# A change to a kernel

A Trainium2 kernel in raw Bass. Each change is traced through the code before it is run; then its result is given, and at the end why.

## The inputs

From the reference program:

~~~python
D_MODEL = 1024
BATCH = 1
SEQ = 256
DEPTH = 2
PLE_DIM = 256
N_MIXERS = 2
D_FF = 2816
FFN_HALF = 0.5
MLA_HEADS = 16
MLA_Q_RANK = 512
MLA_KV_RANK = 256
MLA_NOPE = 64
MLA_ROPE = 32
MLA_V = 64
ROPE_THETA = 10000.0
FOX_HEADS = 16
FOX_HEAD_DIM = 64
Q_BLOCK = 128
EPS = 1e-6
N_MLA_LAYERS = (DEPTH + N_MIXERS - 1) // N_MIXERS
N_FOX_LAYERS = DEPTH // N_MIXERS
DEPTH_2 = 1
BRANCH_W = D_MODEL // 2
POOL_WINDOWS = (2, 4, 8, 16)
N_POOL_GROUPS = len(POOL_WINDOWS)
POOL_GROUP_W = BRANCH_W // N_POOL_GROUPS
DILATED_GROUPS = ((128, 1), (512, 4), (2048, 16))
N_ATT_GROUPS = len(DILATED_GROUPS)
HEAD_DIM = 64
HEADS_PER_GROUP = BRANCH_W // HEAD_DIM
N_ATT_HEADS = N_ATT_GROUPS * HEADS_PER_GROUP
QKV_W = N_ATT_HEADS * HEAD_DIM
NUM_BUCKETS = 32
MAX_DISTANCE = 1024
IN_W = 2 * BRANCH_W + 3 * QKV_W + BRANCH_W + 2 * D_MODEL
RMS_EPS = 1e-6
NEG_INF = -1e30
_drawn_inputs = setup_inputs
def setup_inputs(seed=0):
    out = dict(first_inputs(seed))
    for name, value in second_inputs(seed + 1).items():
        if name != "x":
            out[name + "_2"] = value
    return out
def setup_inputs(seed=0):
    import zlib
    import numpy as np
    out = dict(_drawn_inputs(seed))
    spreads = {}
    factors = {'mla_g_q_lat': 3.292,
     'mla_g_qn': 3.404,
     'mla_g_kn': 3.43,
     'fox_g_qn': 3.068,
     'fox_g_kn': 2.706,
     'norm_gain_2': 3.971,
     'b_gate_2': 28.701,
     'rel_bias_2': 4.641,
     'pool_scale_2': 3.137}
    for name, (base, spread) in spreads.items():
        noise = np.random.default_rng([zlib.crc32(name.encode()), seed]).standard_normal(out[name].shape)
        drawn = base * np.exp(spread * noise) if base else spread * noise
        out[name] = __import__('jax').numpy.asarray(drawn.astype(out[name].dtype))
    for name, factor in factors.items():
        out[name] = (out[name] * factor).astype(out[name].dtype)
    return out
~~~

## The kernel

This version passes the check below. Parts that the changes do not touch are left out, as marked.

~~~python
from contextlib import ExitStack
import numpy as np
import concourse.bass as bass
from concourse import mybir
F32 = mybir.dt.float32
F32R = mybir.dt.float32r
BF16 = mybir.dt.bfloat16
I32 = mybir.dt.int32
ALU = mybir.AluOpType
ACT = mybir.ActivationFunctionType
AX = mybir.AxisListType.X
P = 128
S = 256
NT = S // P
D = 1024
# ... lines 16 to 19 left out
H = 16
QR, KVR, ROPE, NOPE = 512, 256, 32, 64
DQ = NOPE + ROPE
# ... lines 23 to 27 left out
RING = 4
GC = 2048
# ... lines 30 to 75 left out
PLAN, NGROUPS = plan()
def heads_at():
    before = {"mla": (1, 1, 1, 0), "fox": (0, 0, 0, 3), "b2": (0, 0, 0, 2)}
    return {n: tuple([a + b for a, b in zip(PLAN[n][x], before[n])] for x in (2, 3)) for n in before}
HEADS = heads_at()
TABLE_AT = (2, 4, 6)
S_FILL = 10
OT_READS = tuple(HEADS["mla"][1][b] + H for b in range(4))
# ... lines 84 to 89 stand in the diff
FOX_REST = 7
FOX_BLOCKS = ((0, 0), (1, 1), (1, 0))
FOX_SPLITS = (9, 11, 13, 17)
def fox_fill(n):
    return n + (n > 0)
def fox_group(n):
    return 0 if n == 0 else 1 + 2 * n
# ... lines 97 to 100 left out
def build(nc, I, out):
    with ExitStack() as ctx:
        def sem(name):
            return ctx.enter_context(nc.semaphore(name))
# ... lines 105 to 112 left out
        wh = sb("wh", [P, RING, GC], F32R)
        wl = sb("wl", [P, RING, GC], F32R)
# ... lines 115 to 133 left out
        lrs = sb("lrs", [P, 2, NT])
        kss = sb("kss", [P, NT])
        hss = sb("hss", [P, 4, H])
        hrs = sb("hrs", [P, 4, H])
# ... lines 138 to 163 left out
        qn = x("qn", [P, NT, H * DQ])
# ... lines 165 to 168 left out
        lh = x("lh", [P, 6, S], F32R)
        ll = x("ll", [P, 6, S], F32R)
# ... lines 171 to 173 left out
        sqb = x("sqb", [P, 2, H * DQ], offset=o_l + 12 * 1024)
# ... lines 175 to 241 left out
        acc_t = ctx.enter_context(nc.psum_tensor("acc", [P, NT, 2, 512], F32))
# ... lines 243 to 247 left out
        def acc(q, t):
            return acc_t[:, t, q % 2, :]
# ... lines 250 to 256 left out
        raw_in = [sem(f"raw_in{i}") for i in range(RING)]
# ... lines 258 to 263 left out
        w_used = sem("w_used")
        acc_ready = sem("acc_ready")
        acc_read = [sem(f"acc_read{i}") for i in range(2)]
        m_ready = [sem(f"m_ready{i}") for i in range(4)]
        m_read = [sem(f"m_read{i}") for i in range(4)]
        proj_ready = sem("proj_ready")
        h_added = sem("h_added")
        sq_done = sem("sq_done")
        rstd_done = sem("rstd_done")
        xh_done = sem("xh_done")
        silu_done = sem("silu_done")
        ah_done = sem("ah_done")
        gate_done = sem("gate_done")
# ... lines 277 to 282 stand in the diff
        heads_ready = sem("heads_ready")
        q_rotated = sem("q_rotated")
        max_done = sem("max_done")
        exp_done = sem("exp_done")
        rin_done = sem("rin_done")
        forget_exp = sem("forget_exp")
        forget_in = sem("forget_in")
# ... lines 290 to 312 left out
        def acc_reads(q):
            return 2 * (q // 2) + 2
        def tile_ready(eng, q, t, g, i=0, di=0):
            if t == 0 or g is None:
                eng.wait_ge(acc_ready, q + 1 + di * i)
            else:
                eng.wait_ge(w_used, g + 1 + 2 * di * i)
        def columns(g):
# ... lines 321 to 327 stand in the diff
        def copy_kv(eng, fill, t, n):
            src = acc(fill, t).rearrange("p (h d) -> p h d", d=NOPE + HD)
            dk = kn[:, t, :].rearrange("p (h d) -> p h d", d=DQ)[:, 4 * n:4 * n + 4, 0:NOPE]
            dv = vn[:, t, 4 * n * HD:4 * (n + 1) * HD].rearrange("p (h d) -> p h d", d=HD)
            for dst, part in ((dk, src[:, :, 0:NOPE]), (dv, src[:, :, NOPE:])):
                if eng is nc.scalar:
                    c = nc.scalar.activation(dst, part, ACT.Copy, scale=lrs[:, 1, t:t + 1])
                else:
                    c = nc.vector.tensor_scalar(dst, part, lrs[:, 1, t:t + 1], None, ALU.mult)
            c.then_inc(acc_read[fill % 2], 1)
        @block.sync
        def _(sp):
            def room(g, i=0):
                if g >= RING + 2:
                    sp.wait_ge(lo_done, g - RING - 1 + RING * i)
                elif g >= RING:
                    sp.wait_ge(piece_lo, 4 * (g - RING + 1))
            def fetch(g, parts, i=0):
                room(g, i)
                for dst, src in parts:
                    sp.dma_start(dst, src).then_inc(raw_in[g % RING], 16)
            def tall(g, w, row, col, n=512):
                dst = raw[:, g % RING, 0:4 * n].rearrange("p (k n) -> p k n", k=4)
                src = w[row:row + 512, col:col + n].rearrange("(k p) n -> p k n", p=P)
                fetch(g, [(dst[:, 2 * j:2 * j + 2, :], src[:, 2 * j:2 * j + 2, :]) for j in range(2)])
            def wide(g, w, row, col=0):
                dst = raw[:, g % RING, :].rearrange("p (k n) -> p k n", k=2)
                src = w[row:row + 256, col:col + D].rearrange("(k p) n -> p k n", p=P)
                fetch(g, [(dst[:, j:j + 1, :], src[:, j:j + 1, :]) for j in range(2)])
# ... lines 357 to 360 left out
            def ffn(name, w_in, w_out):
# ... lines 362 to 378 left out
                for c in range(FCH):
                    wide(g0 + 2 * FCH + c, w_out, 256 * c)
            def load_x(t):
                sp.dma_start(h[:, t, :], I["x"][0, t * P:(t + 1) * P, :]).then_inc(x_in[t], 16)
            load_x(0)
            ffn("f0", I["ffn1_w_in"][0], I["ffn1_w_out"][0])
            g = PLAN["mla"][0]
            for k in range(2):
                tall(g + k, I["mla_w_in"][0], 512 * k, QR, LAT - QR)
# ... lines 388 to 396 stand in the diff
            def ple(name, i):
                g = PLAN[name][0]
                for k in range(4):
                    wide(g + k, I["ple_w_gate"][i], 256 * k)
                wide(g + 4, I["ple_w_proj"][i], 0)
            ple("p0", 0)
            ffn("f2", I["ffn1_w_in"][1], I["ffn1_w_out"][1])
            g = PLAN["fox"][0]
            for n, c in enumerate(FOX_CHUNKS):
                for k in range(2):
                    tall(g + fox_group(n) + k, I["fox_w_in"][0], 512 * k, 512 * c)
                if n == 0:
                    dst = raw[:, (g + 2) % RING, 0:DK * H].rearrange("p (k n) -> p k n", k=DK)
                    src = I["fox_w_in"][0][:, 3 * D:3 * D + H].rearrange("(k p) n -> p k n", p=P)
                    fetch(g + 2, [(dst[:, 4 * j:4 * j + 4, :], src[:, 4 * j:4 * j + 4, :]) for j in range(2)])
            for k in range(4):
                wide(g + 13 + k, I["fox_w_o"][0], 256 * k)
# ... lines 414 to 428 left out
        def rows_ready(eng, r, t):
# ... lines 430 to 433 left out
            else:
# ... lines 435 to 437 left out
                eng.wait_ge(acc_read[q % 2], acc_reads(q) - 1 + t)
# ... lines 439 to 451 left out
        def _(pe):
# ... lines 453 to 456 left out
            def wait_group(g, i=0):
                pe.wait_ge(lo_done, g - 1 + RING * i)
            def open_acc(q, i=0):
                if q >= 2:
                    pe.wait_ge(acc_read[q % 2], acc_reads(q - 2) + 2 * i)
            def open_tile(q, t):
                if q >= 2:
                    pe.wait_ge(acc_read[q % 2], acc_reads(q - 2) - 1 + t)
# ... lines 465 to 467 left out
            def products(dst, hi, lo, rhs_h, rhs_l, first, last):
                pe.matmul(dst, hi, rhs_h, start=first, stop=False)
                pe.matmul(dst, hi, rhs_l, start=False, stop=False)
                return pe.matmul(dst, lo, rhs_h, start=False, stop=last)
            def tall_group(g, q, ah_, al_, k0, kts, n, first, last, x_wait=None):
                s = g % RING
                for k in range(kts):
                    if x_wait:
                        for t in range(NT):
                            x_wait(t, k0 + k)
                    for t in range(NT):
                        mm = products(acc(q, t)[:, 0:n], ah_[:, k0 + k, t * P:(t + 1) * P],
                                      al_[:, k0 + k, t * P:(t + 1) * P],
                                      wh[:, s, k * n:(k + 1) * n], wl[:, s, k * n:(k + 1) * n],
                                      first and k == 0, last and k == kts - 1)
                        if last and t == 0 and k == kts - 1:
                            mm.then_inc(acc_ready, 1)
                mm.then_inc(w_used, 1)
            def wide_tile(g, q, t, ah_, al_, k0, first, last, between=None, x_wait=None):
                s = g % RING
                for k in range(2):
# ... lines 489 to 499 left out
                    for n in range(2):
                        r = slice(k * D + n * 512, k * D + (n + 1) * 512)
                        mm = pe.matmul(acc(q + n, t), xb, wh[:, s, r], start=False, stop=en)
                        if en and t == 0:
                            mm.then_inc(acc_ready, 1)
                if t == NT - 1:
                    mm.then_inc(w_used, 1)
            def wide_first(g, q, ah_, al_):
# ... lines 508 to 516 left out
                mm.then_inc(w_used, 1)
            def wide_stage(g0, q, ah_, al_, kts, k_first=0, x_wait=None, between=None, tiled=False):
                if not tiled:
                    open_acc(q)
                    open_acc(q + 1)
                last = kts // 2 - 1
                for t in range(NT):
                    if tiled:
                        open_tile(q, t)
                        open_tile(q + 1, t)
                    for j in range(last + 1):
                        if t == 0:
                            wait_group(g0 + j)
                        wide_tile(g0 + j, q, t, ah_, al_, k_first + 2 * j, j == 0, j == last,
                                  between if t and j == last else None, x_wait)
# ... lines 532 to 550 left out
            def first_fill(name, r, g, q, n=512):
                ready = x_wait(name)
                for t in range(NT):
                    open_tile(q, t)
                    for k in range(DK):
# ... lines 556 to 567 left out
                        if t == 0 and k == DK - 1:
                            mm.then_inc(acc_ready, 1)
                        if t == NT - 1 and k % 4 == 3:
                            mm.then_inc(w_used, 1)
            def ffn(name, nname, r, after, r_after, with_p=None):
# ... lines 573 to 581 left out
                def turn_products(c, i=0):
                    b, q = c % 2, q0 + c
                    pe.wait_ge(acc_read[q % 2], acc_reads(q) + 2 * i)
# ... lines 585 to 627 left out
            def heads(ready):
                base = HEADS["mla"][1]
                sq = PLAN["mla"][1] + S_FILL
                def step(i):
# ... lines 632 to 640 left out
                    if 0 <= i - 1 < H:
# ... lines 642 to 651 left out
                        pe.matmul(sc[:, P:3 * P], identb[:, :], causal[:, :],
                                  start=False, stop=True).then_inc(acc_ready, 1)
                    if 0 <= i - 2 < H:
                        j = i - 2
                        pe.wait_ge(acc_read[(sq + j) % 2], acc_reads(sq + j))
# ... lines 657 to 682 left out
            g, q, f, r = PLAN["mla"]
            first_fill("n1", 1, g, q, LAT - QR)
            def turn_latents(ks, fill):
                pe.wait_ge(acc_read[fill % 2], acc_reads(fill))
                for k in ks:
                    if k % 2 == 0:
                        open_m(k // 2, r[k // 2])
                    for t in range(NT):
                        o = (k % 2) * S + t * P
                        mm = turn(k // 2, slice(o, o + P), lat[:, t, k * P:(k + 1) * P])
                    if k % 2:
                        mm.then_inc(m_ready[k // 2], 1)
            open_acc(q + 1)
            for k in range(2):
                wait_group(g + 2 + k)
# ... lines 698 to 721 stand in the diff
                step(i)
            turn_o()
            wide_stage(g + 10, q + 10 + H, xh, xl, DK, 0, o_wait, turn_h("n2", 2))
            ffn("f1", "n2", 2, "n3", 3, with_p=0)
            def ple(name, nname, r, after, r_after):
                g, q, _, _ = PLAN[name]
                fr = PLAN["f1" if name == "p0" else "f3"][3][2]
# ... lines 729 to 734 left out
                wide_stage(g, q, xh, xl, DK, 0, gate_wait, None, True)
                wait_group(g + 4)
                pe.wait_ge(m_read[2], fr + 1)
                s = (g + 4) % RING
                for t in range(NT):
                    for n in range(2):
# ... lines 741 to 747 left out
                        mm.then_inc(acc_ready if t == 0 else (proj_ready, w_used)[n], 1)
# ... lines 749 to 752 left out
            def even(i):
                if i < PAIRS:
                    fill = q + fox_fill(1 if i < PAIRS // 2 else 4)
                    if i % (PAIRS // 2) == 0:
                        pe.wait_ge(acc_read[fill % 2], acc_reads(fill))
# ... lines 758 to 763 left out
                if 0 <= j < PAIRS:
                    fill = q + fox_fill(2 if j < PAIRS // 2 else 5)
                    if j % (PAIRS // 2) == 0:
                        pe.wait_ge(acc_read[fill % 2], acc_reads(fill))
# ... lines 768 to 814 left out
            for k in range(DK):
                w = slice(k * H, (k + 1) * H)
                mm = pe.matmul(acc(q + 1, 0)[0:H, 0:S], wh[:, s, w], xh[:, k, :], start=k == 0, stop=False)
                if k == DK - 1:
                    mm.then_inc(acc_ready, 1)
                pe.matmul(acc(q + 1, 0)[0:H, 0:S], wh[:, s, w], xl[:, k, :], start=False, stop=False)
                mm = pe.matmul(acc(q + 1, 0)[0:H, 0:S], wl[:, s, w], xh[:, k, :], start=False, stop=k == DK - 1)
            mm.then_inc(w_used, 1)
            for n in range(1, 6):
                fill = q + fox_fill(n)
                open_acc(fill)
                for k in range(2):
                    w = fox_group(n) + k
                    wait_group(g + w)
                    for half in range(2):
                        for j in range(2 * half, 2 * half + 2):
                            for t in range(NT):
# ... lines 832 to 835 left out
                                if t == 0 and k == 1 and j == 3:
                                    mm.then_inc(acc_ready, 1)
                        if half:
                            mm.then_inc(w_used, 1)
                        attend((w, half))
                        if (w, half) == (3, 0):
                            pe.wait_ge(acc_read[(q + 1) % 2], acc_reads(q + 1))
# ... lines 843 to 858 left out
            def o_rows(j, t):
# ... lines 860 to 863 left out
                for n in range(2):
# ... lines 865 to 869 left out
                    if j == DK - 1 and t == 0:
                        mm.then_inc(acc_ready, 1)
                if t == NT - 1 and j % 2:
                    mm.then_inc(w_used, 1)
# ... lines 874 to 890 left out
            def even(i):
                if i < NU:
                    grp, n = UNITS[i]
                    for c in B2_QKV[grp][0:2]:
                        fill = q + B2_FILL[c]
                        pe.wait_ge(acc_read[fill % 2], acc_reads(fill))
# ... lines 897 to 952 left out
            def turn_fill(fill, rows):
# ... lines 954 to 958 left out
                mm.then_inc(acc_ready, 1)
            for c in range(len(B2_CHUNKS)):
# ... lines 961 to 987 left out
                if c == 10:
# ... lines 989 to 996 left out
                    mm.then_inc(acc_ready, 1)
                if c == 11:
                    fill = q + B2_MIX
                    open_acc(fill)
                    pe.wait_ge(acc_read[(q + B2_POOL) % 2], acc_reads(q + B2_POOL))
# ... lines 1002 to 1005 left out
                    mm.then_inc(acc_ready, 1)
                if c == 12:
                    pe.wait_ge(acc_read[(q + B2_MIX) % 2], acc_reads(q + B2_MIX))
# ... lines 1009 to 1012 left out
            wide_stage(g + 32, q + B2_PA, yah, yal, 4, 0,
                       lambda t, k: pe.wait_ge(acc_read[(q + B2_YAT) % 2], acc_reads(q + B2_YAT)) if t + k == 0
# ... lines 1015 to 1018 left out
            wide_stage(g + 34, q + B2_PB, ybh, ybl, 4, 0,
                       lambda t, k: pe.wait_ge(acc_read[(q + B2_YBT) % 2], acc_reads(q + B2_YBT)) if t + k == 0
# ... lines 1021 to 1025 left out
            wide_stage(g + 36, q + B2_OUT, zh, zl, DK, 0, merged_wait, None, True)
        @block.scalar
        def _(act):
            act.dma_start(ident[:, :], I["c_mats"][0]).then_inc(ident_in, 16)
            act.dma_start(gains[:, :], I["gains"]).then_inc(gains_in, 16)
# ... lines 1031 to 1033 left out
            def piece(k):
                w = slice(512 * (k % 4), 512 * (k % 4) + 512)
                act.wait_ge(piece_in[k], 16)
                act.activation(wh[:, k // 4, w], raw[:, k // 4, w], ACT.Copy).then_inc(piece_hi, 1)
            def split(g, i=0):
                s, n = g % RING, columns(g)
                act.wait_ge(raw_in[s], raw_at(g) + 32 * i)
                if g >= RING:
                    act.wait_ge(w_used, g - RING + 1 + RING * i)
                act.activation(wh[:, s, 0:n], raw[:, s, 0:n], ACT.Copy).then_inc(hi_done, 1)
            def split_half(n):
# ... lines 1045 to 1047 left out
                act.wait_ge(w_used, g - RING + 1)
# ... lines 1049 to 1052 left out
            def split_to(n):
                for g in range(done[0], min(n, NGROUPS)):
                    split(g)
                done[0] = max(done[0], min(n, NGROUPS))
# ... lines 1057 to 1085 left out
            def ffn(name, r):
# ... lines 1087 to 1095 left out
                def round_a(c, i=0):
                    b = c % 2
                    act.wait_ge(m_ready[b], f0[b] + c // 2 + 1 + i)
                    act.activation(ah[:, bass.ds(i * 4 + 2 * c, 2), :],
                                   M[:, b, :].rearrange("p (k n) -> p k n", k=2), ACT.Copy).then_inc(ah_done, 1)
# ... lines 1101 to 1129 left out
            act.wait_ge(m_read[3], PLAN["n1"][3][3])
# ... lines 1131 to 1139 left out
            def round_latents(ks):
                for k in ks:
                    act.wait_ge(m_ready[k // 2], f[k // 2] + 1)
                    c = G_QLAT + k
                    act.activation(lh[:, k, :], M[:, k // 2, (k % 2) * S:(k % 2 + 1) * S], ACT.Copy,
                                   scale=gains[:, c:c + 1]).then_inc(lh_done, 1)
            split_to(g + 5)
            round_latents(range(4, 6))
            split_to(g + 6)
            for t in range(NT):
                tile_ready(act, q + 1, t, g + 3)
                act.activation(lat[:, t, 0:QR], acc(q + 1, t), ACT.Square, scale=rstd[:, t:t + 1],
# ... lines 1152 to 1193 stand in the diff
                def step(i):
                    if i < H:
                        tb, tn = i % 2, i // 2
                        act.wait_ge(m_ready[tb], f[tb] + tn + 1)
                        if i >= 2:
                            act.wait_ge(acc_ready, sq + i - 1)
                        act.activation(qkT[0:DQ, i % 2, 0:S], M[0:DQ, tb, 0:S], ACT.Copy,
                                       scale=headg[0:DQ, 0:1]).then_inc(m_read[tb], 1)
                    j = i - 1
                    if 0 <= j < H:
# ... lines 1204 to 1206 left out
                        for t, (a, b) in enumerate(((0, P), (P, 3 * P))):
                            act.activation(probs[:, j % 2, a:b], acc(sq + j, 0)[:, a:b], ACT.Exp,
                                           bias=nmx[:, t, j:j + 1], scale=hrs[:, t, j:j + 1],
                                           accum_out=rs[:, t, j:j + 1]).then_inc(acc_read[(sq + j) % 2], 1)
                return step
            def round_rows(fills):
                for b in range(4):
                    act.wait_ge(m_ready[b], fills[b] + 1)
                    t = b // 2
                    act.activation(xh[:, b % 2::2, t * P:(t + 1) * P], M[:, b, :].rearrange("p (k n) -> p k n", k=4),
                                   ACT.Copy).then_inc(oh_done, 1)
# ... lines 1218 to 1254 left out
            def even(i):
                if i < PAIRS:
                    act.wait_ge(m_ready[0], hf[0] + 2 * i + 1)
                    act.activation(qTf[:, :], M[:, 0, 0:S], ACT.Copy, scale=headg[:, 2:3]).then_inc(m_read[0], 1)
                if i in FOX_TURN:
                    j = FOX_TURN[i]
                    act.wait_ge(m_ready[3], hf[3] + turned_at(i) + 1)
                    act.activation(oh[:, j, :], M[:, 3, 0:S], ACT.Copy).then_inc(oh_done, 1)
            def odd(i):
                j = i - 1
                if 0 <= j < PAIRS:
                    act.wait_ge(m_ready[3], hf[3] + probs_at(j) + 1)
                    act.activation(pTf[:, 1, :], M[:, 3, 0:3 * P], ACT.Copy).then_inc(m_read[3], 1)
# ... lines 1268 to 1279 left out
            for n, c in enumerate(FOX_CHUNKS):
# ... lines 1281 to 1292 left out
                for t in range(NT):
# ... lines 1294 to 1296 left out
                    if c < 4:
                        m = n - n // 3
                        if m >= 2:
                            act.wait_ge(heads_ss, 8 + 2 * (m - 2) + t + 1)
                        act.activation(sqf[:, m % 2, t, :], acc(fill, t), ACT.Square,
                                       scale=scaled(5, t)).then_inc(heads_sq, 1)
# ... lines 1303 to 1305 left out
                    if n == 0:
                        if t == 0:
                            act.wait_ge(acc_read[q % 2], acc_reads(q - 2))
                        act.activation(qf[:, t, 0:512], acc(q, t), ACT.Copy).then_inc(acc_read[q % 2], 1)
# ... lines 1310 to 1319 left out
            def even(i):
                if i < NU:
                    n = 256 if UNITS[i][0] == 0 else 512
                    act.wait_ge(m_ready[0], hf[0] + 2 * i + 1)
                    act.activation(qT2[:, 0:n], M[:, 0, 0:n], ACT.Copy, scale=HD ** -0.5).then_inc(m_read[0], 1)
                if i:
                    act.wait_ge(m_ready[3], hf[3] + i)
                    act.activation(pT2[:, 1, :], M[:, 3, :], ACT.Copy).then_inc(m_read[3], 1)
# ... lines 1328 to 1348 left out
            for c, (what, j) in enumerate(B2_CHUNKS):
                fill = q + B2_FILL[c]
                for k in range(2):
# ... lines 1352 to 1359 left out
                    if k == 1:
                        for t in range(NT):
                            if what in ("q", "v"):
                                tile_ready(act, fill, t, g + w)
                                act.activation(qkv[:, j % 2, 0 if what == "q" else 2, t, :], acc(fill, t),
                                               ACT.Copy, scale=scaledp(t)).then_inc(acc_read[fill % 2], 1)
# ... lines 1366 to 1369 left out
                            elif what == "g":
                                act.wait_ge(acc_read[fill % 2], acc_reads(fill) - 1 + t)
# ... lines 1372 to 1382 left out
                if c == 12:
                    pf = q + B2_YAT
                    for k in range(4):
                        act.wait_ge(acc_ready, pf + 1)
# ... lines 1387 to 1405 left out
        def _(dve):
            done = [2]
            steps = [0]
            def link(ins):
                steps[0] += 1
                ins.then_inc(v_step, 1)
                dve.wait_ge(v_step, steps[0])
# ... lines 1413 to 1417 left out
            def split(g, i=0):
                s, n = g % RING, columns(g)
                dve.wait_ge(hi_done, g - 1 + RING * i)
# ... lines 1421 to 1430 left out
            def split_to(n):
                for g in range(done[0], min(n, NGROUPS)):
                    split(g)
                done[0] = max(done[0], min(n, NGROUPS))
# ... lines 1435 to 1568 left out
            def rest_latents(ks):
                for k in ks:
                    if k % 2 == 0:
                        dve.wait_ge(lh_done, (k - 4) % 6 + 2)
                    c = G_QLAT + k
                    e = dve.scalar_tensor_tensor(ll[:, k, :], M[:, k // 2, (k % 2) * S:(k % 2 + 1) * S],
                                                 gains[:, c:c + 1], lh[:, k, :].bitcast(F32),
                                                 ALU.mult, ALU.subtract)
                    if k % 2:
                        e.then_inc(m_read[k // 2], 1)
            def rotate(eng, x1, x2, table, tmp, ln):
# ... lines 1580 to 1582 left out
                ln(eng.tensor_tensor(x2, tmp[2], tmp[3], ALU.add))
            split_to(g + 5)
            rest_latents(range(4, 6))
# ... lines 1586 to 1588 left out
                dve.tensor_scalar(lat[:, t, 0:QR], acc(q + 1, t), rstd[:, t:t + 1], None, ALU.mult)\
                   .then_inc(acc_read[(q + 1) % 2], 1)
            split_to(g + 7)
            dve.wait_ge(acc_read[q % 2], acc_reads(q))
            for t in range(NT):
                rotate(dve, kpe[:, t, 0:16], kpe[:, t, 16:32], [tab[:, 1, t, c, :] for c in range(4)],
                       [kpr[:, 0, 0:16], kpr[:, 0, 16:32], kpr[:, 1, 0:16], kpr[:, 1, 16:32]], link)
# ... lines 1596 to 1642 stand in the diff
                def step(i):
                    j = i - 1
                    if 0 <= j < H:
                        dve.wait_ge(acc_ready, sq + j + 1)
                        sc = acc(sq + j, 0)
                        mx = mxp[:, j % 2, :]
# ... lines 1649 to 1655 stand in the diff
                        dve.wait_ge(m_ready[tb], f[tb] + tn + 1)
                        if i >= 2:
                            dve.wait_ge(acc_ready, sq + i - 1)
                        dve.wait_ge(m_read[tb], r[tb] + 2 * tn + 1)
                        dve.tensor_scalar(qkT[0:DQ, i % 2, S:2 * S], M[0:DQ, tb, S:2 * S],
                                          headg[0:DQ, 1:2], None, ALU.mult).then_inc(m_read[tb], 1)
                    j = i - 2
                    if 0 <= j < H:
# ... lines 1664 to 1667 left out
                        dve.wait_ge(acc_read[(sq + j) % 2], acc_reads(sq + j))
# ... lines 1669 to 1691 left out
                split_to(done[0] + 1)
                rest(nname, r, 1)
            first = done[0]
            step = heads()
            for i in range(H + 3):
                step(i)
                if 4 <= i < 4 * (g + 14 - first + 1):
# ... lines 1699 to 1704 stand in the diff
            def ple(name, nname, r, after):
                g, q, _, _ = PLAN[name]
                def embed(t, n):
                    fill = q + 2 + n
                    if t == 0:
                        dve.wait_ge(acc_ready, fill + 1)
                    elif n == 0:
                        dve.wait_ge(proj_ready, 1 if name == "p0" else 2)
                    else:
                        dve.wait_ge(w_used, g + 5)
                    dve.wait_ge(acc_read[(q + n) % 2], acc_reads(q + n))
                    cols = slice(512 * n, 512 * n + 512)
                    dve.tensor_tensor(gate[:, t, cols], acc(fill, t), gate[:, t, cols], ALU.mult)\
                       .then_inc(acc_read[fill % 2], 1)
                    dve.wait_ge(acc_read[fill % 2], acc_reads(fill) - 1 + t)
                    e = dve.tensor_tensor(h[:, t, cols], h[:, t, cols], gate[:, t, cols], ALU.add)
# ... lines 1721 to 1740 left out
            def sum_heads(m):
                for t in range(NT):
                    dve.wait_ge(heads_sq, 8 + 2 * m + t + 1)
                    dve.tensor_reduce(hss[:, t, 8 * (m % 2):8 * (m % 2) + 8], heads3(sqf[:, m % 2, t, :], HD),
                                      AX, ALU.add).then_inc(heads_ss, 1)
            def scale_heads(m):
                n = m + m // 2
                fill = q + fox_fill(n)
                if n == 0:
                    dve.wait_ge(acc_read[fill % 2], acc_reads(fill))
                for t in range(NT):
                    dve.wait_ge(heads_rstd, 8 + 2 * m + t + 1)
# ... lines 1753 to 1804 left out
            dve.wait_ge(w_used, g + 3)
# ... lines 1806 to 1852 left out
            def odd(i):
                if i < NU:
                    grp, n = UNITS[i]
                    for lane in range(2):
# ... lines 1857 to 1875 left out
                        dve.tensor_reduce(nv, pv, AX, ALU.max, negate=True).then_inc(max_done, 1)
# ... lines 1877 to 1910 left out
            for c, (what, j) in enumerate(B2_CHUNKS):
# ... lines 1912 to 1940 left out
                if c == 11:
                    pf = q + B2_MIX
                    for t in range(NT):
                        tile_ready(dve, pf, t, None)
                        dve.wait_ge(acc_read[(q + B2_FILL[10]) % 2], acc_reads(q + B2_FILL[10]))
# ... lines 1946 to 1974 left out
            for t in range(NT):
                for n in range(2):
# ... lines 1977 to 1981 left out
                    dve.wait_ge(acc_read[fill % 2], acc_reads(fill) - 1 + t)
# ... lines 1983 to 1999 left out
        def _(pool):
            steps = [0]
            def link(ins):
                steps[0] += 1
                ins.then_inc(p_step, 1)
                pool.wait_ge(p_step, steps[0])
            def inverse_rms(dst, src, n, width, signal):
                link(pool.tensor_scalar(dst, src, 1.0 / width, EPS, ALU.mult, ALU.add))
                pool.tensor_tensor(dst, dst, mhalf[:, 0:n], ALU.pow).then_inc(signal, 1)
# ... lines 2009 to 2012 left out
            link(pool.memset(mhalf[:, :], -0.5))
            pool.wait_ge(piece_in[5], 16)
            pool.dma_start(tri[:, :], I["c_mats"][1]).then_inc(small_in, 16)
            pool.dma_start(causal_f[:, :], I["c_mats"][2]).then_inc(small_in, 16)
            pool.dma_start(onehot[:, :], I["c_onehot"]).then_inc(small_in, 16)
            pool.dma_start(rb[0:32, :], I["rel_bias_2"]).then_inc(small_in, 16)
            for n in range(2):
                pool.dma_start(hraw[HD * n:HD * n + HD, :], I["head_gains"]).then_inc(small_in, 16)
            pool.dma_start(rgain[:, :, :], bass.AP(I["rope_gains"].tensor, 0, [[0, P], [ROPE, 2], [1, ROPE]]))\
               .then_inc(small_in, 16)
            pool.dma_start(bf[:, :], bass.AP(I["fox_b_f"].tensor, 0, [[0, P], [1, H]])).then_inc(small_in, 16)
            pool.dma_start(freq[:, :], bass.AP(I["c_freq"].tensor, 0, [[0, P], [1, 16]])).then_inc(small_in, 16)
            pool.dma_start(posi[:, :], I["pos"]).then_inc(small_in, 16)
            norm(0)
            norm(1)
            for n, (c, width) in enumerate(((1, KVR), (0, QR))):
# ... lines 2029 to 2047 stand in the diff
                    link(e)
                    pool.tensor_tensor(x1, m4[0], m4[1], ALU.subtract)
                    e = pool.tensor_tensor(x2, m4[2], m4[3], ALU.add)
                    if t:
                        e.then_inc(q_rotated, 1)
# ... lines 2053 to 2059 stand in the diff
            pool.dma_start(p_n[:, :, :], I["p"][0, 0].rearrange("(t p) n -> p t n", p=P)).then_inc(p_in, 16)
            for j in range(NRUN):
                pool.dma_start(scratch[:, j, :, :], bass.AP(compact, 128 * j, [[TAB, H8], [0, RUN], [1, 128]]))\
                    .then_inc(table_wide, 16)
            for r in range(2, 6):
                norm(r)
            for c in range(4):
                for t in range(NT):
                    pool.wait_ge(heads_ss, 8 + 2 * c + t + 1)
                    o = hrs[:, t, 8 * (c % 2):8 * (c % 2) + 8]
                    link(pool.tensor_scalar(o, hss[:, t, 8 * (c % 2):8 * (c % 2) + 8], 1.0 / HD, EPS,
                                            ALU.mult, ALU.add))
                    link(pool.tensor_tensor(o, o, mhalf[:, 0:8], ALU.pow))
                    pool.tensor_scalar(o, o, rstd[:, t:t + 1], None, ALU.mult).then_inc(heads_rstd, 1)
# ... lines 2074 to 2080 left out
            pool.wait_ge(m_ready[3], PLAN["n6"][2][3])
            pool.dma_start(p_n[:, :, :], I["p"][1, 0].rearrange("(t p) n -> p t n", p=P)).then_inc(p_in, 16)
# ... lines 2083 to 2086 left out
            pool.dma_start(bass.AP(h_d, 0, [[D, P], [P * D, NT], [1, D]]), h[:, :, :]).then_inc(h_out, 16)
            for t in range(NT):
                for b in range(2):
                    pool.wait_ge(m_ready[2 * t + b], PLAN["n8"][2][2 * t + b] + 1)
            pool.wait_ge(h_out, 16)
            for n in range(2):
                pool.dma_start(h[RUN * n:RUN * n + RUN, :, :],
                               bass.AP(h_d, n * D, [[RES * D, RUN], [2 * D, NT], [1, D]])).then_inc(hp_in, 16)
            pool.dma_start(bands[:, :, :, :], I["c_bands"]).then_inc(b2_small, 16)
            pool.dma_start(wp[:, :, :], I["w_pool_2"][0].rearrange("g c d -> c g d")).then_inc(b2_small, 16)
# ... lines 2097 to 2128 left out
            pool.dma_start(fg[:, :], bass.AP(I["final_gain_2"].tensor, 0, [[0, P], [1, D]])).then_inc(fg_in, 16)
# ... lines 2130 to 2141 left out
            pool.wait_ge(acc_read[fill % 2], acc_reads(fill))
# ... lines 2143 to 2176 left out
def kernel(**inputs):
# ... lines 2178 to 2192 left out
    feed, I = {}, {}
    for name, a in arrays.items():
        feed[f"in_{name}_dram"] = a
        I[name] = nc.dram_tensor(f"in_{name}_dram", a.shape, mybir.dt.from_np(a.dtype), kind="ExternalInput").ap()
# ... lines 2197 to 2200 left out
~~~

## The check

Each version is built for the chip and then run in the instruction-level simulator with its race detector on. The run must end, and the outputs must be finite and agree with the reference within bounds. A version can fail by a data race, a semaphore race, a deadlock, NaN or inf, wrong values, a read of memory that it has not written, or a refusal by the build. The simulator fills memory that was never written with NaN and refuses most reads of bytes that still belong to an earlier tile.

## Change 1, to the kernel above

~~~diff
--- before.py
+++ after.py
@@ -84,6 +84,8 @@
 OT_FILLS = tuple(HEADS["mla"][0][b] + (H // 2, H // 2, H, H)[b] for b in range(4))
 B2_END = tuple(HEADS["b2"][1][b] + U_FILLS[b] for b in range(4))
 PAIRS = H // 2
+MLA_KV, MLA_Q = (4, 7), (5, 6, 8, 9)
+MLA_KV_FILL, MLA_Q_FILL = (2, 6), (4, 5, 8, 9)
 FOX_CHUNKS = [0, 2, 4, 1, 3, 5]
 FOX_TURN = {j + 3: j for j in range(PAIRS)}
 FOX_AT = {(7, 0): 0, (8, 0): 1, (8, 1): 2, (10, 0): 3, (10, 1): 4, (12, 0): 5, (12, 1): 6}
@@ -277,6 +279,7 @@
         lat_sq = sem("lat_sq")
         lat_rstd = sem("lat_rstd")
         lh_done = sem("lh_done")
+        kv_ready = sem("kv_ready")
         heads_sq = sem("heads_sq")
         heads_ss = sem("heads_ss")
         heads_rstd = sem("heads_rstd")
@@ -321,7 +324,7 @@
             gm, gx = PLAN["mla"][0], PLAN["fox"][0]
             if g in (gm, gm + 1):
                 return 4 * (LAT - QR)
-            if gm + 6 <= g < gm + 10:
+            if g - gm in MLA_Q:
                 return 4 * 4 * DQ
             return DK * H if g == gx + 2 else GC
         block = ctx.enter_context(nc.Block())
@@ -388,9 +391,9 @@
             for k in range(2):
                 tall(g + 2 + k, I["mla_w_in"][0], 512 * k, 0)
             for c in range(2):
-                wide(g + 4 + c, I["mla_w_ukv"][0], 0, D * c)
-            for c in range(4):
-                tall(g + 6 + c, I["mla_w_uq"][0], 0, 4 * DQ * c, 4 * DQ)
+                wide(g + MLA_KV[c], I["mla_w_ukv"][0], 0, D * c)
+                for n in (2 * c, 2 * c + 1):
+                    tall(g + MLA_Q[n], I["mla_w_uq"][0], 0, 4 * DQ * n, 4 * DQ)
             for k in range(4):
                 wide(g + 10 + k, I["mla_w_o"][0], 256 * k)
             ffn("f1", I["ffn2_w_in"][0], I["ffn2_w_out"][0])
@@ -698,24 +701,36 @@
                 tall_group(g + 2 + k, q + 1, xh, xl, 4 * k, 4, QR, k == 0, k == 1)
                 if k == 0:
                     turn_latents(range(4, 6), q)
+            def keys_values(c):
+                s = (g + MLA_KV[c]) % RING
+                wait_group(g + MLA_KV[c])
+                if c == 0:
+                    pe.wait_ge(m_read[2], r[2] + 1)
+                for n in range(2):
+                    fill = q + MLA_KV_FILL[c] + n
+                    open_acc(fill)
+                    for t in range(NT):
+                        for k in range(2):
+                            w = slice(k * D + n * 512, k * D + (n + 1) * 512)
+                            mm = products(acc(fill, t), lh[:, 4 + k, t * P:(t + 1) * P], ll[:, 4 + k, t * P:(t + 1) * P],
+                                          wh[:, s, w], wl[:, s, w], k == 0, k == 1)
+                        mm.then_inc(acc_ready if t == 0 else (kv_ready, w_used)[n], 1)
+                    if c + n == 0:
+                        turn_latents(range(4), q + 1)
             for c in range(2):
-                wide_stage(g + 4 + c, q + 2 + 2 * c, lh, ll, 2, 4,
-                           (lambda t, k: pe.wait_ge(m_read[2], r[2] + 1)) if c == 0 else None,
-                           None, c == 0)
-                if c == 0:
-                    turn_latents(range(4), q + 1)
-            for c in range(4):
-                open_acc(q + 6 + c)
-                wait_group(g + 6 + c)
+                keys_values(c)
                 if c == 0:
                     pe.wait_ge(m_read[0], r[0] + 1)
                     pe.wait_ge(m_read[1], r[1] + 1)
-                tall_group(g + 6 + c, q + 6 + c, lh, ll, 0, 4, 4 * DQ, True, True)
+                for n in (2 * c, 2 * c + 1):
+                    open_acc(q + MLA_Q_FILL[n])
+                    wait_group(g + MLA_Q[n])
+                    tall_group(g + MLA_Q[n], q + MLA_Q_FILL[n], lh, ll, 0, 4, 4 * DQ, True, True)
             def mla_ready(i):
                 if i % 8 == 0:
                     pe.wait_ge(q_rotated, i // 8 + 1)
                     pe.wait_ge(heads_ready, NT * (i // 8 + 1))
-                    fill = q + 5
+                    fill = q + MLA_KV_FILL[i // 8] + 1
                     pe.wait_ge(acc_read[fill % 2], acc_reads(fill))
             step = heads(mla_ready)
             for i in range(H + 3):
@@ -1152,42 +1167,50 @@
                                accum_out=lss[:, 0, t:t + 1]).then_inc(lat_sq, 1)
             split_to(g + 7)
             kn4 = kn.rearrange("p t (h d) -> p t h d", d=DQ)
-            for c in range(2):
-                for n in range(2):
-                    fill = q + 2 + 2 * c + n
-                    tile_ready(act, fill, 0, g + 4 + c)
-                    if c == 0:
-                        act.wait_ge(acc_read[fill % 2], acc_reads(fill - 2))
-                    act.wait_ge(lat_rstd, 1)
-                    copy_kv(nc.scalar, fill, 0, 2 * c + n)
-                if c == 0:
-                    split_to(g + 8)
-                    round_latents(range(4))
-                else:
-                    split_to(g + 9)
+            def keys_values(c, n):
+                fill = q + MLA_KV_FILL[c] + n
+                tile_ready(act, fill, 0, g + MLA_KV[c])
+                act.wait_ge(lat_rstd, 1)
+                copy_kv(nc.scalar, fill, 0, 2 * c + n)
+            def square_keys(c):
                 act.wait_ge(table_out, 16)
                 for t in range(NT):
                     for n in range(2):
-                        fill = q + 2 + 2 * c + n
+                        fill = q + MLA_KV_FILL[c] + n
                         act.wait_ge(acc_read[fill % 2], acc_reads(fill))
-                    act.activation(sqb[:, t, 512 * c:512 * c + 512].rearrange("p (h d) -> p h d", d=NOPE),
+                    act.activation(sqb[:, t, 1024 * c:1024 * c + 512].rearrange("p (h d) -> p h d", d=NOPE),
                                    kn4[:, t, 8 * c:8 * c + 8, 0:NOPE], ACT.Square).then_inc(heads_sq, 1)
             def square_queries(c):
                 w = slice(768 * c, 768 * c + 768)
-                for t in range(NT):
-                    for fill in (PLAN["mla"][1] + 6 + 2 * c, PLAN["mla"][1] + 7 + 2 * c):
+                q = PLAN["mla"][1]
+                for t in range(NT):
+                    for n in (2 * c, 2 * c + 1):
+                        fill = q + MLA_Q_FILL[n]
                         act.wait_ge(acc_read[fill % 2], acc_reads(fill))
-                    act.wait_ge(heads_ss, 2 * NT)
+                    act.wait_ge(heads_ss, 2 * NT * c + NT)
                     act.activation(sqb[:, t, w], qn[:, t, w], ACT.Square).then_inc(heads_sq, 1)
-            for c in range(4):
-                fill = q + 6 + c
-                tile_ready(act, fill, 0, g + 6 + c)
+            def queries(n):
+                fill = q + MLA_Q_FILL[n]
+                tile_ready(act, fill, 0, g + MLA_Q[n])
                 act.wait_ge(lat_rstd, 2 + 1)
-                act.activation(qn[:, 0, 384 * c:384 * c + 384], acc(fill, 0)[:, 0:384], ACT.Copy,
+                act.activation(qn[:, 0, 384 * n:384 * n + 384], acc(fill, 0)[:, 0:384], ACT.Copy,
                                scale=lrs[:, 0, 0:1]).then_inc(acc_read[fill % 2], 1)
-                if c == 1:
-                    square_queries(0)
-                split_to(g + 10 + c // 2)
+            keys_values(0, 0)
+            round_latents(range(4))
+            keys_values(0, 1)
+            split_to(g + 8)
+            square_keys(0)
+            queries(0)
+            split_to(g + 9)
+            queries(1)
+            square_queries(0)
+            split_to(g + 10)
+            keys_values(1, 0)
+            keys_values(1, 1)
+            split_to(g + 11)
+            square_keys(1)
+            queries(2)
+            queries(3)
             def heads():
                 f, _ = HEADS["mla"]
                 sq = PLAN["mla"][1] + S_FILL
@@ -1596,47 +1619,55 @@
             heads3 = lambda ap, d: ap.rearrange("p (h d) -> p h d", d=d)
             def sum_keys(c):
                 for t in range(NT):
-                    dve.wait_ge(heads_sq, NT * c + t + 1)
+                    dve.wait_ge(heads_sq, 2 * NT * c + t + 1)
                     o = hss[:, 2 + t, 8 * c:8 * c + 8]
-                    link(dve.tensor_reduce(o, heads3(sqb[:, t, 512 * c:512 * c + 512], NOPE), AX, ALU.add))
+                    link(dve.tensor_reduce(o, heads3(sqb[:, t, 1024 * c:1024 * c + 512], NOPE), AX, ALU.add))
                     dve.tensor_scalar(o, o, kss[:, t:t + 1], None, ALU.add).then_inc(heads_ss, 1)
             def sum_queries(c):
                 for t in range(NT):
-                    dve.wait_ge(heads_sq, 2 * NT + NT * c + t + 1)
+                    dve.wait_ge(heads_sq, 2 * NT * c + NT + t + 1)
                     dve.tensor_reduce(hss[:, t, 8 * c:8 * c + 8],
                                       heads3(sqb[:, t, 768 * c:768 * c + 768], DQ),
                                       AX, ALU.add).then_inc(heads_ss, 1)
             def scale_keys(c):
                 for t in range(NT):
-                    dve.wait_ge(heads_rstd, NT * c + t + 1)
+                    dve.wait_ge(heads_rstd, 2 * NT * c + t + 1)
                     kv = heads3(kn[:, t, :], DQ)[:, 8 * c:8 * c + 8]
                     by = hrs[:, 2 + t, 8 * c:8 * c + 8].unsqueeze(2)
                     dve.tensor_tensor(kv[:, :, 0:NOPE], kv[:, :, 0:NOPE], by.to_broadcast([P, 8, NOPE]), ALU.mult)
                     dve.tensor_tensor(kv[:, :, NOPE:DQ], kpe[:, t, :].unsqueeze(1).to_broadcast([P, 8, ROPE]),
                                       by.to_broadcast([P, 8, ROPE]), ALU.mult).then_inc(heads_ready, 1)
-            for c in range(2):
-                for n in range(2):
-                    fill = q + 2 + 2 * c + n
-                    tile_ready(dve, fill, 1, g + 4 + c)
-                    dve.wait_ge(lat_rstd, 2)
-                    copy_kv(nc.vector, fill, 1, 2 * c + n)
-                if c == 0:
-                    rest_latents(range(4))
-                split_to(g + 8 + c)
-                sum_keys(c)
-                if c:
-                    scale_keys(0)
-            for c in range(4):
-                fill = q + 6 + c
-                tile_ready(dve, fill, 1, g + 6 + c)
+            def keys_values(c, n):
+                fill = q + MLA_KV_FILL[c] + n
+                if n == 0:
+                    dve.wait_ge(kv_ready, c + 1)
+                else:
+                    dve.wait_ge(w_used, g + MLA_KV[c] + 1)
+                dve.wait_ge(lat_rstd, 2)
+                copy_kv(nc.vector, fill, 1, 2 * c + n)
+            def queries(n):
+                fill = q + MLA_Q_FILL[n]
+                tile_ready(dve, fill, 1, g + MLA_Q[n])
                 dve.wait_ge(lat_rstd, 2 + 2)
-                dve.tensor_scalar(qn[:, 1, 384 * c:384 * c + 384], acc(fill, 1)[:, 0:384], lrs[:, 0, 1:2], None,
+                dve.tensor_scalar(qn[:, 1, 384 * n:384 * n + 384], acc(fill, 1)[:, 0:384], lrs[:, 0, 1:2], None,
                                   ALU.mult).then_inc(acc_read[fill % 2], 1)
-                if c == 0:
-                    scale_keys(1)
-                if c == 1:
-                    sum_queries(0)
-                split_to(g + 10 + c // 2)
+            keys_values(0, 0)
+            rest_latents(range(4))
+            keys_values(0, 1)
+            split_to(g + 8)
+            sum_keys(0)
+            queries(0)
+            split_to(g + 9)
+            queries(1)
+            scale_keys(0)
+            sum_queries(0)
+            split_to(g + 10)
+            keys_values(1, 0)
+            keys_values(1, 1)
+            split_to(g + 11)
+            sum_keys(1)
+            queries(2)
+            queries(3)
             def heads():
                 f, r = HEADS["mla"]
                 sq = PLAN["mla"][1] + S_FILL
@@ -1649,7 +1680,7 @@
                         dve.tensor_reduce(mx[:, 0:1], sc[:, 0:P], AX, ALU.max, negate=True)
                         link(dve.tensor_reduce(mx[:, 1:2], sc[:, P:3 * P], AX, ALU.max, negate=True))
                         if j % 8 == 0:
-                            dve.wait_ge(heads_rstd, 2 * NT + NT * (j // 8) + NT)
+                            dve.wait_ge(heads_rstd, 2 * NT * (j // 8) + 2 * NT)
                         dve.tensor_tensor(nmx[:, :, j], mx, hrs[:, 0:NT, j], ALU.mult).then_inc(max_done, 1)
                     if i < H:
                         tb, tn = i % 2, i // 2
@@ -1699,6 +1730,8 @@
                     split_quarter(i % 4)
                 if i == 1:
                     sum_queries(1)
+                if i == 3:
+                    scale_keys(1)
             rest_rows(OH["mla"])
             matrix_out(g + 10, q + 10 + H, 2, "n2")
             ffn("f1", 2, "n3")
@@ -2029,19 +2062,18 @@
                 for t in range(NT):
                     pool.wait_ge(lat_sq, 2 * t + 2 if n == 0 else 2 * NT + t + 1)
                     inverse_rms(lrs[:, c, t:t + 1], lss[:, c, t:t + 1], 1, width, lat_rstd)
-            for n in range(2 * NT):
-                c, t = n // NT, n % NT
-                pool.wait_ge(heads_ss, n + 1)
-                inverse_rms(hrs[:, 2 + t, 8 * c:8 * c + 8], hss[:, 2 + t, 8 * c:8 * c + 8], 8, DQ, heads_rstd)
             for c in range(2):
                 for t in range(NT):
-                    for n in range(2):
-                        fill = PLAN["mla"][1] + 6 + 2 * c + n
+                    pool.wait_ge(heads_ss, 2 * NT * c + t + 1)
+                    inverse_rms(hrs[:, 2 + t, 8 * c:8 * c + 8], hss[:, 2 + t, 8 * c:8 * c + 8], 8, DQ, heads_rstd)
+                for t in range(NT):
+                    for n in (2 * c, 2 * c + 1):
+                        fill = PLAN["mla"][1] + MLA_Q_FILL[n]
                         pool.wait_ge(acc_read[fill % 2], acc_reads(fill))
                     qv = qn[:, t, :].rearrange("p (h d) -> p h d", d=DQ)[:, 8 * c:8 * c + 8]
                     tb = [tab[:, 0, t, j, :].unsqueeze(1).to_broadcast([P, 8, 16]) for j in range(4)]
                     x1, x2 = qv[:, :, NOPE:NOPE + 16], qv[:, :, NOPE + 16:DQ]
-                    pool.wait_ge(heads_sq, 2 * NT + 2 * c + t + 1)
+                    pool.wait_ge(heads_sq, 2 * NT * c + NT + t + 1)
                     m4 = [rt[:, 2 * t + m // 2, 8 * (m % 2):8 * (m % 2) + 8, :] for m in range(4)]
                     for m, (x, j) in enumerate(((x1, 0), (x2, 1), (x1, 2), (x2, 3))):
                         e = pool.tensor_tensor(m4[m], x, tb[j], ALU.mult)
@@ -2053,7 +2085,7 @@
                     else:
                         link(e)
                 for t in range(NT):
-                    pool.wait_ge(heads_ss, 2 * NT + 2 * c + t + 1)
+                    pool.wait_ge(heads_ss, 2 * NT * c + NT + t + 1)
                     inverse_rms(hrs[:, t, 8 * c:8 * c + 8], hss[:, t, 8 * c:8 * c + 8], 8, DQ, heads_rstd)
             pool.wait_ge(m_ready[3], PLAN["n2"][2][3])
             pool.wait_ge(table_out, 16)
~~~

### Trace

1. The hunks, in order.
   - Constants: `MLA_KV, MLA_Q = (4, 7), (5, 6, 8, 9)` give weight groups; `MLA_KV_FILL, MLA_Q_FILL = (2, 6), (4, 5, 8, 9)` give accumulator fills.
   - New semaphore `kv_ready`.
   - `columns`: 1536 columns for the query groups.
   - SP: fetch order is now key/value, two queries, key/value, two queries.
   - PE: `keys_values` replaces `wide_stage`; `mla_ready` waits on fill q+3 or q+7.
   - ACT: new order; `sqb` key columns move to `1024 * c`; the `heads_ss` wait changes.
   - DVE: new order and counts for `heads_sq`, `heads_rstd`, `kv_ready`, `w_used`; `scale_keys(1)` moves to i == 3 of the heads loop.
   - Pool: one loop over c, keys then queries.

2. Does SP fetch in ring order? The loop gives `wide(g+4)`, `tall` g+5 and g+6, `wide(g+7)`, `tall` g+8 and g+9. Groups ascend, each with two DMAs on `raw_in[g % RING]`. `columns` gives 4·4·96 = 1536 for 5, 6, 8 and 9, matching `4 * DQ` wide tiles with four k, and GC = 2048 for 4 and 7. The widths agree.

3. PE counts. The fills run q+2, q+3, q+4, q+5, q+6, q+7, q+8, q+9, and the groups run 4 to 9. In `keys_values`, n=0 puts t=0 on `acc_ready` and t=1 on `kv_ready`; n=1 puts t=0 on `acc_ready` and t=1 on `w_used`. Each fill therefore makes one `acc_ready` increment and each group one `w_used` increment. `tall_group` does the same, so `acc_ready >= fill + 1` and `w_used >= group + 1` keep their meaning. For t=1, DVE waits `kv_ready >= c + 1` or `w_used >= g + MLA_KV[c] + 1`; both increments ride on the last product into that bank.

4. ACT no longer waits `acc_reads(fill - 2)` before `copy_kv`. Can its increment mix with the older fill's? The removed stage was tiled for c = 0, opening tile by tile. Now `open_acc(fill)` makes PE wait for both reads of fill-2 before any product. ACT reads only after `acc_ready`, so increments of consecutive same-parity fills are ordered. `acc_t[:, t, q % 2, :]` gives each (t, parity) its own 2 KiB bank, so an ACT read of t=0 beside PE writing t=1 hits different banks, which the Trainium skill's PSUM page permits.

5. Latents. PE waits `m_read[2]` at c = 0, which `rest_latents(range(4, 6))` raises after k=5. The turn of k 0 to 3 now sits between fills q+2 and q+3 and waits for `acc_reads(q + 1)`, raised by both DVE writes of `lat`. Those come before DVE's `keys_values(0, 0)`, so there is no cycle. ACT takes fill q+2, then rounds; `lh_done` reaches 6, and DVE's waits are 4 at k=0 and 6 at k=2. Queries start after `m_read[0]` and `m_read[1]`.

6. `heads_sq` has only ACT as producer here: keys 0 make 1, 2; queries 0 make 3, 4; keys 1 make 5, 6; queries 1 make 7, 8. DVE waits 4c+t+1 for keys and 4c+2+t+1 for queries. Pool's rotation uses 4c+2+t+1, so the in-place rotation follows the square that reads `qn`. `heads_ss` (DVE) and `heads_rstd` (Pool) follow the same sequence. `nmx` waits 4 at j=0 and 8 at j=8, both after the query values. The total is 8, as the later `8 + 2 * m` expects.

7. `sqb` reuse. Keys 0 use columns 0–511, queries 0 use 0–767, keys 1 use 1024–1535, queries 1 use 768–1535. Queries 0 over keys 0 needs both sums: `2 * NT * 0 + NT` = 2. Keys 1 touch neither of the earlier two, so no wait is needed. Queries 1 over keys 1 waits for 4 + 2 = 6, the last `sum_keys(1)` increment. The end, 1536, is exactly H·DQ. The first write still follows `table_out`.

8. Could the split order stall? ACT splits 7 after kv 0 (needs w_used g+4), 8 after query 0 (g+5), 9 after `square_queries(0)` (g+6), 10 after kv 1 (g+7). Each needs groups PE has finished or can finish: w_used g+6 needs `acc_read` of q+2, already given by ACT and DVE. DVE mirrors these splits after work that ACT does not need later lows for. `square_queries(0)` needs DVE's `queries(0)`, `queries(1)` and `sum_keys(0)`, all earlier on DVE than `sum_queries(0)`. Both end at g+11, as before, so `first` is unchanged.

9. Pool against DVE: `scale_keys(0)` needs values 1 and 2, made before Pool waits on queries. Pool's keys 1 need `heads_ss` 5 and 6, from `sum_keys(1)` before the heads loop. `scale_keys(1)` at i=3 needs values 5 and 6, which precede Pool's queries 1. `sum_queries(1)` still needs 7 and 8, its old count, so the unseen ACT call site need not move.

10. Is kn complete when PE reads it? At i=0: `q_rotated` 1, `heads_ready` 2, fill q+3; heads 0–7 come from fills q+2 and q+3. At i=8: `heads_ready` 4 and fill q+7. DVE raises 3 and 4 after its step 3, which needs PE only a few heads along. Would i=16 index past the tuple? The guard is in lines left out, but without one the old form would wait for `q_rotated` 3 from a two-trip loop; passing code implies i < H. DVE's late writes cover heads 8–15 of kn, while PE is on early heads.

11. `scale_keys(1)` now keeps `kpe` live into the heads loop, until after its step 3. The address of `kpe`, and whether a heads buffer shares it, is left out; the printed lines show no overlap. The scale reads `hrs[:, 2 + t, 8:16]`, disjoint from the query rows Pool may be writing. `hss` and `hrs` have separate rows for keys and queries.

12. Weighing: counts, fills, groups and overlays close under the new interleaving. The riskiest access is `square_queries(1)` over keys 1 in `sqb`, closed by `act.wait_ge(heads_ss, 2 * NT * c + NT)`. The residual risk is the unseen placement of `kpe`. The forecast is a pass.

Verdict before the run: it passes the check (chance of passing: 82 in 100).

### Result

The version passed the check. It also gave the right result on a Trainium2 chip.

## Why change 1 passed

A near version deadlocked:

~~~text
DeadlockException: Deadlock detected!
simulate(): machine quiescent with 14 timeline(s) still parked — deadlock:
  Core 0: DVE waits for ACT, ACT waits for DVE.
  The program has branches, so an instruction said to be still to come may never run.
  Core 0: DVE is stuck at I-8577 (TensorReduce, kernel.py:1628): heads_sq (Sem149) is 2 and must be >= 3. ACT I-6845 (Activation, kernel.py:1190) would add 1, but comes 1 instruction after I-6844, where ACT is stuck; 13 more instructions would add to it.
  Core 0: ACT is stuck at I-6844 (EventSemaphore, just before kerne
~~~

From that version to this one:

~~~diff
--- before.py
+++ after.py
@@ -1186,5 +1186,6 @@
                 for t in range(NT):
                     for n in (2 * c, 2 * c + 1):
-                        act.wait_ge(acc_read[MLA_Q_FILL[n] % 2], acc_reads(q + MLA_Q_FILL[n]))
+                        fill = q + MLA_Q_FILL[n]
+                        act.wait_ge(acc_read[fill % 2], acc_reads(fill))
                     act.wait_ge(heads_ss, 2 * NT * c + NT)
                     act.activation(sqb[:, t, w], qn[:, t, w], ACT.Square).then_inc(heads_sq, 1)
~~~

The easily broken point is the pair of waits in `square_queries`, which now choose fills through `MLA_Q_FILL`. The tuple holds offsets, while the semaphore is chosen by the absolute fill's parity. Here `fill = q + MLA_Q_FILL[n]` feeds both `acc_read[fill % 2]` and `acc_reads(fill)`. The kernel before the change likewise added the base before taking `fill % 2`.

The near version took parity from the offset alone. That differs only when q is odd. `PLAN` is not printed, but the deadlock implies odd q, because with even q the two texts are the same.

Take q = 2m+1. Query 1 uses fill q+5 = 2m+6, so its target is 2m+8. The wrong index `5 % 2` selects `acc_read[1]`, which stands at 2m+6 after fill q+4. It reaches 2m+8 only when both tiles of fill q+6 are read. ACT's share is `keys_values(1, 0)`, after `square_queries(0)`. DVE's share comes after `sum_queries(0)`, which needs the squares.

The message fits: DVE wants `heads_sq` at 3 and it is 2, and the increment is at I-6845, one instruction after I-6844, where ACT is stuck. The message is cut before naming ACT's semaphore, but the other two waits before that activation are met: the n = 0 target of 2m+6 on `acc_read[0]` is reached with fill q+3, and DVE, already in `sum_queries(0)`, has raised `heads_ss` to 2. That leaves the n = 1 wait. The rule comes from the code: the index of an `acc_read` wait must be the parity of the absolute fill whose reads its target counts.

The trace in hindsight. The forecast was right. Step 8 decided it: `square_queries(0)` needs DVE's two query reads and `sum_keys(0)`, all earlier on DVE than `sum_queries(0)`. The trace never tested the parity of the `acc_read` index against the base q, the point where the near version broke, so its closing of the counts is incomplete there. Step 10 inferred the guard on i, step 11 left the placement of `kpe` open, and step 9 relied on an unseen ACT call site. The pass settles these for this build in the simulator; the correct chip result agrees but proves no ordering by itself.

To carry over. When fill numbers move into a table of offsets, check at every wait that the semaphore's parity index and its target count are both computed from base plus offset. Try an odd base, since an even one hides the difference.
